# A change to a kernel

A Trainium2 kernel in Tile. Each change is traced through the code before it is run; then its result is given, and at the end why.

## The inputs

From the reference program:

~~~python
D_MODEL = 2048
BATCH = 1
SEQ = 512
DEPTH = 1
CHUNK = 64
N_MIXERS = 2
N_RWKV = (DEPTH + N_MIXERS - 1) // N_MIXERS
N_MAMBA = DEPTH // N_MIXERS
RWKV_HEAD = 64
RWKV_HEADS = D_MODEL // RWKV_HEAD
LORA_DECAY = 96
LORA_ICLR = 96
LORA_VALUE = 64
LORA_GATE = 256
GN_EPS = 64e-5
SSM_INNER = 2 * D_MODEL
SSM_HEAD = 64
SSM_HEADS = SSM_INNER // SSM_HEAD
SSM_GROUPS = 8
SSM_HPG = SSM_HEADS // SSM_GROUPS
SSM_STATE = 128
SSM_CONV = 4
SSM_BC = SSM_GROUPS * SSM_STATE
SSM_CONV_DIM = SSM_INNER + 2 * SSM_BC
SSM_PROJ = SSM_INNER + SSM_CONV_DIM + SSM_HEADS
FFN_HIDDEN = 5504
FFN_CONV = 3
RMS_EPS = 1e-6
N_MOD = 6
kernel_name = "rwkv7_mamba2_convffn_sandwich_adaln_trunk"
~~~

The reference program's inputs, by name, type and shape:

~~~text
x: float32 [1, 512, 2048]
c: float32 [1, 2048]
ada_w: float32 [2048, 12288]
ada_b: float32 [12288]
ada_table: float32 [1, 12288]
norm_mix_pre: float32 [1, 2048]
norm_mix_post: float32 [1, 2048]
norm_ffn_pre: float32 [1, 2048]
norm_ffn_post: float32 [1, 2048]
rwkv_mu: float32 [1, 6, 2048]
rwkv_w_rkv: float32 [1, 3, 2048, 2048]
rwkv_w0: float32 [1, 2048]
rwkv_w1: float32 [1, 2048, 96]
rwkv_w2: float32 [1, 96, 2048]
rwkv_a0: float32 [1, 2048]
rwkv_a1: float32 [1, 2048, 96]
rwkv_a2: float32 [1, 96, 2048]
rwkv_v0: float32 [0, 2048]
rwkv_v1: float32 [0, 2048, 64]
rwkv_v2: float32 [0, 64, 2048]
rwkv_g1: float32 [1, 2048, 256]
rwkv_g2: float32 [1, 256, 2048]
rwkv_k_k: float32 [1, 2048]
rwkv_k_a: float32 [1, 2048]
rwkv_r_k: float32 [1, 32, 64]
rwkv_ln_w: float32 [1, 2048]
rwkv_ln_b: float32 [1, 2048]
rwkv_w_o: float32 [1, 2048, 2048]
ssm_w_in: float32 [0, 2048, 10304]
ssm_conv_w: float32 [0, 4, 6144]
ssm_conv_b: float32 [0, 6144]
ssm_dt_bias: float32 [0, 64]
ssm_a_log: float32 [0, 64]
ssm_d: float32 [0, 64]
ssm_norm: float32 [0, 4096]
ssm_w_out: float32 [0, 4096, 2048]
ffn_w_in: float32 [1, 2048, 11008]
ffn_conv_w: float32 [1, 3, 11008]
ffn_conv_b: float32 [1, 11008]
ffn_w_out: float32 [1, 5504, 2048]
~~~

## The kernel

This version passes the check below. Parts that the changes do not touch are left out, as marked.

~~~python
from contextlib import ExitStack
import numpy as np
import concourse.bacc as bacc
import concourse.bass as bass
import concourse.tile as tile
from concourse import mybir
from concourse.bass_utils import run_bass_kernel_spmd
F32 = mybir.dt.float32
F32R = mybir.dt.float32r
AF = mybir.ActivationFunctionType
ALU = mybir.AluOpType
T = 512
P = 128
HD = 64
NC = T // HD
CH = 8
KAPPA = float(np.exp(-0.5))
RMS_EPS = 1e-6
GN_EPS = 64e-5
VEC_D = ["b0", "b1", "b2", "b3", "b4", "b5", "t0", "t1", "t2", "t3", "t4", "t5", "npre", "npost", "fpre", "fpost",
         "mu0", "mu1", "mu2", "mu3", "mu4", "mu5", "w0", "a0", "kk", "ka", "rk", "lnw", "lnb", "c"]
VI = {n: i for i, n in enumerate(VEC_D)}
class Cfg:
    def __init__(self, D, F, LW, LA, LG):
        self.D, self.F, self.LW, self.LA, self.LG = D, F, LW, LA, LG
        self.KT = D // P
        self.FT = F // P
        self.GT = LG // P
        self.units = plan(self)
        self.nchunks = -(-len(self.units) // CH)
def out_passes(kt):
    sizes = []
    while kt:
        s = 8 if kt >= 10 else (6 if kt >= 8 else min(kt, 2))
        sizes.append(s)
        kt -= s
    return sizes
def plan(g):
    KT, FT, GT = g.KT, g.FT, g.GT
    u = []
    nv0 = min(3, KT - 2) if KT > 2 else 0
    for kt in range(KT):
        u += [("w1", kt, 0), ("a1", kt, 0)] + [("g1", kt, j) for j in range(GT)]
# ... lines 44 to 55 left out
        if b:
            u += [("g2", j, b - 1) for j in range(GT)]
    u += [("g2", j, KT - 1) for j in range(GT)]
    u += [("wo", kt, b) for kt in range(KT) for b in (0, 1)]
    for b in range(2, KT):
        u += [("wo", kt, b) for kt in range(KT)]
    nf = min(2, FT)
    u += [("fi", kt, q * FT + j) for kt in range(KT) for j in range(nf) for q in (0, 1)]
    for j in range(nf, FT):
        u += [("fi", kt, q * FT + j) for q in (0, 1) for kt in range(KT)]
    b0 = 0
    for n in out_passes(KT):
        u += [("fo", f, b) for f in range(FT) for b in range(b0, b0 + n)]
        b0 += n
    return u
def consts():
    i = np.arange(P)
    col = {}
    parts = []
    def add(name, a):
        col[name] = (sum(p.shape[1] for p in parts), a.shape[1])
        parts.append(a.astype(np.float32))
    h, m = i // HD, i % HD
    j = np.arange(HD)
    add("id64", (m[:, None] == j[None]).astype(np.float32))
    add("bo", (h[:, None] == h[None]).astype(np.float32))
    add("bo64", (h[:, None] == h[None]) / 64.0)
    add("cen", np.eye(P) - (h[:, None] == h[None]) / 64.0)
    strict = (j[None] < m[:, None]).astype(np.float32)
    add("m1", np.concatenate([strict, np.ones((P, HD)), strict], 1))
    incl = (m[:, None] <= j[None]).astype(np.float32)
    one = np.ones((P, HD), np.float32)
    hA = (h == 0)[:, None]
    add("m2", np.concatenate([np.where(hA, one, incl), np.where(hA, incl, one)], 1))
    add("mq", np.concatenate([np.where(hA, one, incl), np.where(hA, incl, one)], 1))
    sc = np.ones((P, T), np.float32)
    sc[:, ::HD] = 0
    add("scan", sc)
    add("sel", (i % 32 == 0).astype(np.float32)[:, None])
    return np.concatenate(parts, 1), col
CONST, CCOL = consts()
def body(ctx, tc, g, ap):
    nc = tc.nc
    KT, FT, GT, D = g.KT, g.FT, g.GT, g.D
    V, S, G, PE = nc.vector, nc.scalar, nc.gpsimd, nc.tensor
    PSUM, DRAM = bass.MemoryType.PSUM, bass.MemoryType.DRAM
    cp = ctx.enter_context(tc.tile_pool(name="cp", bufs=1))
    wp = ctx.enter_context(tc.tile_pool(name="wp", bufs=1))
    pp = ctx.enter_context(tc.tile_pool(name="pp", bufs=1, space=PSUM))
    dp = ctx.enter_context(tc.tile_pool(name="dp", bufs=1, space=DRAM))
    def bank(i, shape=(P, T)):
        return pp.tile(list(shape), F32, tag=f"b{i}", name=f"bk{i}")
    def dram(name, shape):
        return dp.tile(list(shape), F32, tag=name, name=name)
    vec = cp.tile([P, len(VEC_D), KT], F32, name="vec")
    S.dma_start(vec, ap["vec"])
    fvec = cp.tile([P, 4, 2 * FT], F32, name="fvec")
    S.dma_start(fvec, ap["fvec"])
    ones = cp.tile([P, P], F32, name="ones")
    V.memset(ones, 1.0)
    def vc(name, kt):
        return vec[:, VI[name], kt:kt + 1]
    eps_r = cp.tile([P, 1], F32, name="eps_r")
    V.memset(eps_r, RMS_EPS)
    eps_g = cp.tile([P, 1], F32, name="eps_g")
    V.memset(eps_g, GN_EPS)
    bt = cp.tile([P, 6, KT], F32, name="bt")
    V.tensor_tensor(bt, vec[:, 0:6, :], vec[:, 6:12, :], ALU.add)
    oka = cp.tile([P, KT], F32, name="oka")
    V.tensor_scalar(oka, vec[:, VI["ka"], :], -1.0, 1.0, ALU.mult, ALU.add)
    csig = cp.tile([P, KT], F32, name="csig")
    S.activation(csig, vec[:, VI["c"], :], AF.Sigmoid)
    cs = cp.tile([P, KT], F32, name="cs")
    V.tensor_tensor(cs, csig, vec[:, VI["c"], :], ALU.mult)
    shm = cp.tile([P, KT], F32, name="shm")
    sm = cp.tile([P, KT], F32, name="sm")
    mods = {q: cp.tile([P, KT], F32, name=f"mod{q}") for q in (2, 3, 4, 5)}
    wst = {"load": 0, "split": 0, "use": 0, "raw": {}, "half": {}}
    def w_load():
        c = wst["load"]
        if c >= g.nchunks:
            return
        r = wp.tile([P, CH * P], F32, tag="wr", name="wr", bufs=3)
        nc.sync.dma_start(r, ap["w"][c])
        wst["raw"][c] = r
        wst["load"] = c + 1
    def w_split():
        h = wst["split"]
        c, o = h // 2, (h % 2) * (CH // 2) * P
        if c >= g.nchunks:
            return
        n = CH // 2 * P
        r = wst["raw"][c][:, o:o + n]
        hi = wp.tile([P, n], F32R, tag="wh", name="wh", bufs=4)
        lo = wp.tile([P, n], F32R, tag="wl", name="wl", bufs=4)
        S.copy(hi, r)
        V.tensor_tensor(lo, r, hi.bitcast(F32), ALU.subtract)
        wst["half"][h] = (hi, lo)
        wst["split"] = h + 1
    def unit(*key):
        i = wst["use"]
        assert g.units[i] == key, (i, g.units[i], key)
        h = i // (CH // 2)
        while wst["load"] < min(g.nchunks, h // 2 + 3):
            w_load()
        while wst["split"] <= min(2 * g.nchunks - 1, h + 2):
            w_split()
        hi, lo = wst["half"][h]
        o = (i % (CH // 2)) * P
        wst["use"] = i + 1
        return hi[:, o:o + P], lo[:, o:o + P]
    sides, fast, urgent = [], [], []
    nt = [0]
    def tick():
        nt[0] += 1
        for s in list(sides):
            for _ in range(2 if s in fast and nt[0] % 2 else 1):
                if s in urgent:
                    with tc.high_priority(HURRY):
                        end = next(s, "end")
                else:
                    end = next(s, "end")
                if end == "end":
                    sides.remove(s)
                    break
    def drain(*gens):
        while any(s in sides for s in gens):
            tick()
    def mm3(out, key, x, start, stop, m=P, kp=P):
        wh, wl = unit(*key)
        xh, xl = x
        PE.matmul(out, wh[0:kp, 0:m], xh[0:kp], start=start, stop=False)
        PE.matmul(out, wh[0:kp, 0:m], xl[0:kp], start=False, stop=False)
        PE.matmul(out, wl[0:kp, 0:m], xh[0:kp], start=False, stop=stop)
        tick()
    def split(pool, src, tag, bufs, parts=P, tagl=None):
        hi = pool.tile([P, T], F32R, tag=tag + "h", name=tag + "h", bufs=bufs)
        lo = pool.tile([P, T], F32R, tag=tag + "l", name=tag + "l", bufs=bufs)
        S.copy(hi[0:parts], src)
        V.tensor_tensor(lo[0:parts], src, hi[0:parts].bitcast(F32), ALU.subtract)
        return hi, lo
    def rstd(pool, acc, b, name):
        ps = bank(b)
        PE.matmul(ps, ones, acc, start=True, stop=True)
        return rstd_of(pool, ps, name)
    def rstd_of(pool, ps, name):
        r = pool.tile([P, T], F32, tag=name, name=name)
        S.activation(r, ps, AF.Ln, bias=eps_r, scale=1.0 / D)
        S.activation(r, r, AF.Exp, scale=-0.5)
        return r
    def exps(after, *acts):
        with tc.issue_after(after.ins):
            last = S.preload_act_table_set("natural_log_exp_and_others")
        for a in acts:
            with tc.issue_after(last.ins):
                last = S.activation(*a[0], **a[1])
        return last
    HURRY = 300
    XB = KT + 1
    xp = ctx.enter_context(tc.tile_pool(name="xp", bufs=1))
    early = ExitStack()
    kp_ = early.enter_context(tc.tile_pool(name="kcp", bufs=1))
    cst = kp_.tile([P, CONST.shape[1]], F32, name="cst")
    S.dma_start(cst, ap["cst"])
    def K(name):
        o, n = CCOL[name]
        return cst[:, o:o + n]
    lp = early.enter_context(tc.tile_pool(name="lp", bufs=1))
    d_th, d_al = dram("d_th", (P, T)), dram("d_al", (P, T))
    d_sg = [dram(f"d_sg{j}", (P, T)) for j in range(GT)]
    d_xk = [dram(f"d_xk{i}", (P, T)) for i in range(KT)]
    d_xr = [dram(f"d_xr{i}", (P, T)) for i in range(KT)]
    d_v = [dram(f"d_v{i}", (P, T)) for i in range(KT)]
    d_vt = [dram(f"d_vt{i}", (T, P)) for i in range(KT)]
    d_y = [dram(f"d_y{i}", (P, T)) for i in range(KT)]
    d_x1 = [dram(f"d_x1{i}", (P, T)) for i in range(KT)]
    hp_stack = ExitStack()
    hp = hp_stack.enter_context(tc.tile_pool(name="hp", bufs=1))
    h_t = [hp.tile([P, T + 1], F32, tag=f"h{k}", name=f"h{k}") for k in range(KT)]
    s1 = ExitStack()
    sp = s1.enter_context(tc.tile_pool(name="sp", bufs=1))
    crep = sp.tile([P, KT, 32], F32, name="crep")
    V.tensor_copy(crep, cs.unsqueeze(2).to_broadcast([P, KT, 32]))
    ada_q = {}
    def ada_load(kt):
        if kt < KT:
            hs = []
            hk = -(-KT // 2)
            for q in range(0, KT, hk):
                t = sp.tile([P, hk, 2 * P], F32, tag="ada", name="ada", bufs=3)
                n = min(hk, KT - q)
                nc.sync.dma_start(t[:, 0:n], ap["ada1"][kt, :, q:q + n])
                hs += [t[:, i] for i in range(n)]
            ada_q[kt] = hs
    acc = sp.tile([P, T], F32, name="acc")
    for kt in range(KT):
        nc.sync.dma_start(h_t[kt][:, 1:T + 1], ap["xT"][kt])
    ada_load(0)
    ada_load(1)
    for kt in range(KT):
# ... lines 256 to 258 left out
        else:
            sq = sp.tile([P, T], F32, tag="xn", name="sq", bufs=3)
            S.activation(sq, xt, AF.Square)
            V.tensor_tensor(acc, acc, sq, ALU.add)
    rs1 = rstd(sp, acc, 0, "rs1")
    def gemv(kt):
        if kt >= KT:
            return
        ps = bank(7)
        rows = ada_q.pop(kt)
        for q in range(KT):
            j = q % 4
            PE.matmul(ps[32 * j:32 * j + 32, 0:2 * P], crep[:, q], rows[q], start=q < 4, stop=q >= KT - 4)
        ev = sp.tile([P, 2 * P], F32, tag="ev", name="ev", bufs=2)
        n = min(4, KT) * 32
        S.copy(ev[0:n], ps[0:n, 0:2 * P])
        ada_q[("ev", kt)] = (ev, n)
    def gsel(kt):
        if kt >= KT:
            return
        ev, n = ada_q.pop(("ev", kt))
        ps = bank(7)
        for q in range(2):
            PE.matmul(ps[:, q:q + 1], ev[0:n, q * P:(q + 1) * P], K("sel")[0:n], start=True, stop=True)
        V.tensor_tensor(shm[:, kt:kt + 1], ps[:, 0:1], bt[:, 0, kt:kt + 1], ALU.add)
        V.tensor_tensor(sm[:, kt:kt + 1], ps[:, 1:2], bt[:, 1, kt:kt + 1], ALU.add)
        V.tensor_scalar(sm[:, kt:kt + 1], sm[:, kt:kt + 1], 1.0, vc("npre", kt), ALU.add, ALU.mult)
    def hslot():
        return (xp.tile([P, T], F32R, tag="xh", name="xh", bufs=XB), xp.tile([P, T], F32R, tag="xl", name="xl", bufs=XB))
    def split_to(hl, src):
        S.copy(hl[0], src)
        V.tensor_tensor(hl[1], src, hl[0].bitcast(F32), ALU.subtract)
        return hl
# ... lines 292 to 296 left out
    def pre(kt):
        if kt >= KT:
            return
        h = h_t[kt]
        xn = sp.tile([P, T], F32, tag="xn", name="xn", bufs=3)
        G.tensor_tensor(xn, h[:, 1:T + 1], rs1, ALU.mult)
        V.memset(h[:, 0:1], 0.0)
        S.activation(h[:, 1:T + 1], xn, AF.Identity, bias=shm[:, kt:kt + 1], scale=sm[:, kt:kt + 1])
        xxs[kt] = sp.tile([P, T], F32, tag="xx", name="xx", bufs=2)
        G.tensor_tensor(xxs[kt], h[:, 0:T], h[:, 1:T + 1], ALU.subtract)
# ... lines 307 to 311 left out
    for kt in range(KT):
# ... lines 313 to 315 left out
        def mixed(m):
            t = sp.tile([P, T], F32, tag="xm", name="xm", bufs=4)
            V.scalar_tensor_tensor(t, xx, vc(f"mu{m}", kt), h[:, 1:T + 1], ALU.mult, ALU.add)
            return t
# ... lines 320 to 332 left out
    for src, n, fn, dst in [(lbank[0], g.LW, AF.Tanh, d_th), (lbank[1], g.LA, AF.Copy, d_al)] + [
            (lbank[2 + j], P, AF.Sigmoid, d_sg[j]) for j in range(GT)]:
        t = sp.tile([P, T], F32, tag="xm", name="lr", bufs=4)
# ... lines 336 to 338 left out
    def ada_jobs(pool, vis, bk, pace, KS=2):
        QC = min(512, D)
        nb = QC // P
        todo = [(vi, q, k0) for vi in vis for q in range(D // QC) for k0 in range(0, KT, KS)]
        got = {}
        done = []
        def fetch(i):
            if i < len(todo):
                vi, q, k0 = todo[i]
                got[i] = pool.tile([P, KS, QC], F32, tag="js", name="js", bufs=2)
                nc.sync.dma_start(got[i], ap["ada2"][vi - 2, q, :, k0:k0 + KS])
        def finish():
            vi, q, a = done.pop()
            ps = bank(bk)
            for b in range(nb):
                PE.matmul(ps[:, b:b + 1], a[:, b * P:(b + 1) * P], ones[:, 0:1], start=True, stop=True)
            V.tensor_tensor(mods[vi][:, q * nb:(q + 1) * nb], ps[:, 0:nb], bt[:, vi, q * nb:(q + 1) * nb], ALU.add)
        fetch(0)
        fetch(1)
        yield
        t = 0
        for n, (vi, q, k0) in enumerate(todo):
            if k0 == 0:
                a = pool.tile([P, QC], F32, tag="ja", name="ja", bufs=1)
            w = got.pop(n)
            for i in range(KS):
                k = k0 + i
                if k == 0:
                    V.tensor_scalar(a, w[:, i], cs[:, k:k + 1], None, ALU.mult)
                else:
                    V.scalar_tensor_tensor(a, w[:, i], cs[:, k:k + 1], a, ALU.mult, ALU.add)
                if i == KS - 1:
                    fetch(n + 2)
                if k0 >= KT // 2 and done:
                    finish()
                t += 1
                yield
                if t % pace[0] < pace[1]:
                    yield
            if k0 + KS >= KT:
                done.append((vi, q, a))
        for _ in range(6):
            yield
        finish()
    vp_stack = ExitStack()
    vp = vp_stack.enter_context(tc.tile_pool(name="vp", bufs=1))
    def v_out(ps, b):
        vs = vp.tile([P, T], F32, tag="vs", name="vs", bufs=2)
        S.copy(vs, ps)
        G.dma_start(d_v[b], vs)
        yield
        tp = bank(2 + b % 2)
        for q in range(T // P):
            PE.matmul(tp[:, q * P:(q + 1) * P], vs[:, q * P:(q + 1) * P], K("cen"), start=True, stop=True)
        vt = vp.tile([P, T // P, P], F32, tag="vt", name="vt", bufs=2)
        V.tensor_copy(vt, tp.rearrange("p (q c) -> p q c", c=P))
        G.dma_start(d_vt[b].rearrange("(q p) c -> p q c", p=P), vt)
        yield
    def x_rest():
        for kt in range(KT):
            h = h_t[kt]
            xx = vp.tile([P, T], F32, tag="xx", name="xx", bufs=2)
            V.tensor_tensor(xx, h[:, 0:T], h[:, 1:T + 1], ALU.subtract)
            for m, d in ((1, d_xk), (0, d_xr)):
                t = vp.tile([P, T], F32, tag=f"xm{m}", name="xm", bufs=2)
                V.scalar_tensor_tensor(t, xx, vc(f"mu{m}", kt), h[:, 1:T + 1], ALU.mult, ALU.add)
                G.dma_start(d[kt], t)
                yield
    xrest = x_rest()
    sides.append(xrest)
    jobs = ada_jobs(vp, (4,), 7, (4, 1), 1)
# ... lines 410 to 413 left out
    def kinner(name, b, x, ps):
        for kt in range(KT):
            mm3(ps, (name, kt, b), x[kt], kt == 0, kt == KT - 1)
        return ps
# ... lines 418 to 426 left out
    def next_x(dst, x, kt):
        t = lp.tile([P, T], F32, tag="rl", name="rl", bufs=3)
        nc.sync.dma_start(t, dst[kt])
        x[kt] = split_to(hslot(), t)
    def kouter(name, blocks, banks, x, after=None):
        ps = [bank(b) for b in banks]
        for kt in range(KT):
            for i, b in enumerate(blocks):
                mm3(ps[i], (name, kt, b), x[kt], kt == 0, kt == KT - 1)
            if after:
                after(kt)
        return ps
# ... lines 439 to 444 left out
        for _ in o:
# ... lines 446 to 449 left out
    lop = early.enter_context(tc.tile_pool(name="lop", bufs=1))
    ip = early.enter_context(tc.tile_pool(name="ip", bufs=1))
    ss_stack = ExitStack()
    pool_of = [ss_stack.enter_context(tc.tile_pool(name="scn1", bufs=1))]
    def c2(tag, bufs=1, shape=(P, NC, HD)):
        return pool_of[0].tile(list(shape), F32, tag=tag, name=tag, bufs=bufs)
    BND = [c2(f"bnd{i}", 1, (P, NC, 3, HD)) for i in range(2)]
    AB = c2("Ab", 1, (P, NC, P))
# ... lines 458 to 461 left out
    def lora_load(name, d, n):
        t = lp.tile([P, T], F32, tag="rl", name="rl", bufs=3)
        nc.sync.dma_start(t[0:n], d[0:n])
        lor[name] = split(lop, t[0:n], "lo" + name[-1], 1, n)
    lora_load("w0", d_th, g.LW)
    lora_load("w1", d_al, g.LA)
    d_bnd = [dram(f"d_bnd{i}", (P, NC, 3, HD)) for i in range(KT)]
# ... lines 469 to 471 left out
    BP = 4 if KT % 4 == 0 else 2
    NB = KT // BP
    BLK = BP * 32
    d_tn = [dram(f"d_tn{i}", (BP, 2, 2, NC, 32, 32)) for i in range(NB)]
    d_tt = [dram(f"d_tt{i}", (BP, 2, 2, NC, 32, 32)) for i in range(NB)]
    HV = (slice(0, HD), slice(HD, P))
    def flat(t):
        return t.rearrange("p c i -> p (c i)")
    def stage1(p, kps, zps):
        kf = kps
        sw = c2("sw")
        S.activation(flat(sw), zps[0], AF.Sigmoid, bias=vc("w0", p))
        a = c2("a")
        S.activation(flat(a), zps[1], AF.Sigmoid, bias=vc("a0", p))
        sq = c2("sq")
# ... lines 487 to 492 left out
        E = c2("v", 2, (P, NC, HD + 1))
# ... lines 494 to 503 left out
        S.activation(rs, rs, AF.Exp, scale=-0.5)
        kp = c2("kp")
# ... lines 506 to 512 left out
        for i, hv in enumerate(HV):
            V.tensor_tensor(bnd[hv, :, 2 - 2 * i], kp[hv], Ei[hv], ALU.mult)
        yield
        for i, hv in enumerate(HV):
            V.scalar_tensor_tensor(AB[hv, :, HD - i * HD:P - i * HD], kk[hv], -1.0, E[hv, :, 0:HD], ALU.mult, ALU.mult)
        b = c2("cs")
        V.tensor_tensor(flat(b), flat(kk), flat(a), ALU.mult)
        for i, hv in enumerate(HV):
            V.tensor_tensor(bnd[hv, :, 2 * i], b[hv], Ei[hv], ALU.mult)
        G.dma_start(d_bnd[p], bnd)
        yield
        gs = c2("big", 1, (P, NC, 3 * HD))
        for c0 in range(0, NC, 2):
            gp = bank(5 + (c0 // 2) % 2, (P, 2, 3 * HD))
            for c in (c0, c0 + 1):
                PE.matmul(gp[:, c - c0], AB[:, c], bnd[:, c].rearrange("p s i -> p (s i)"), start=True, stop=True)
            V.tensor_tensor(gs[:, c0:c0 + 2], gp, K("m1").unsqueeze(1).to_broadcast([P, 2, 3 * HD]), ALU.mult)
            yield
        G.dma_start(d_gs[p], gs)
        yield
    def inverse(n):
        A = ip.tile([P, 32, 32], F32, tag="ia", name="ia")
        X = ip.tile([P, 32, 32], F32, tag="ix", name="ix")
        t = ip.tile([P, 32 * 8 + 16], F32, tag="it", name="it")
        for _ in range(8):
            yield
        for q in range(BP):
            for h in range(2):
                for d in range(2):
                    o = ((q * 2 + h) * 2 + d) * NC
                    f = 2 * HD * (1 - h) + d * 32
                    src = d_gs[n * BP + q][h * HD + d * 32:h * HD + d * 32 + 32, :, f:f + 32]
                    nc.sync.dma_start(A[o:o + NC], src.rearrange("t c j -> c t j"))
            yield
        V.memset(X[0:BLK], 0.0)
        Xf = X.rearrange("p i j -> p (i j)")
        V.memset(Xf[0:BLK, 0:1024:33], 1.0)
        for _ in range(8):
            yield
        for j in range(31):
            m, w = 31 - j, j + 1
            tv = t[0:BLK, 0:m * w].rearrange("p (i q) -> p i q", q=w)
            V.tensor_tensor(tv, A[0:BLK, j + 1:32, j:j + 1].to_broadcast([BLK, m, w]),
                            X[0:BLK, j:j + 1, 0:w].to_broadcast([BLK, m, w]), ALU.mult)
            V.tensor_tensor(X[0:BLK, j + 1:32, 0:w], X[0:BLK, j + 1:32, 0:w], tv, ALU.add)
            yield
# ... lines 559 to 563 left out
    def load_a(p):
        n, q = p // BP, p % BP
        rhs = c2("rhs", 1, (P, NC, P))
        ab = c2("sw", 1, (P, NC, 32))
        for i, hv in enumerate(HV):
            nc.sync.dma_start(rhs[hv], d_gs[p][hv, :, HD * i:HD * i + P])
            o = 2 * HD * (1 - i)
            nc.sync.dma_start(ab[i * HD + 32:i * HD + 64], d_gs[p][i * HD + 32:i * HD + 64, :, o:o + 32])
        tn = c2("tn", 1, (P, NC, 32))
        for h in range(2):
            nc.sync.dma_start(tn[h * HD:h * HD + 32], d_tn[n][q, h, 0].rearrange("c i j -> i c j"))
            for d in range(2):
                o = h * HD + d * 32
                nc.sync.dma_start(TT[o:o + 32, :, o:o + 32], d_tt[n][q, h, d].rearrange("c i j -> i c j"))
        return rhs, ab, tn
    def load_b(p):
        for i, hv in enumerate(HV):
            nc.sync.dma_start(BH[hv, :, HD - i * HD:P - i * HD], d_bnd[p][hv, :, 2 * i])
        E = c2("Ei")
        nc.sync.dma_start(E, d_e[p])
        kp = c2("kp")
        nc.sync.dma_start(kp, d_kp[p])
        sv = c2("sv", 1, (P, NC, 2, HD))
        vt = d_vt[p].rearrange("(c t) (h i) -> h t c i", t=HD, i=HD)
        nc.sync.dma_start(sv[HD:P, :, 0], vt[0])
        nc.sync.dma_start(sv[0:HD, :, 1], vt[1])
        return E, kp, sv
    def solve(p):
        rhs, ab, tn = ld_a.pop(p)
        up = bank(3, (P, NC, 32))
        us = c2("us", 1, (P, NC, 32))
        for c in range(NC):
            for h in range(2):
                lo = slice(h * HD + 32, h * HD + 64)
                PE.matmul(up[h * HD:h * HD + 32, c], ab[lo, c], TT[lo, c, lo], start=True, stop=True)
        S.copy(us[0:32], up[0:32])
        V.tensor_copy(us[64:96], up[64:96])
        yield
        yield
        wz = bank(3, (P, NC, 32))
        for c in range(NC):
            for h in range(2):
                hi = slice(h * HD, h * HD + 32)
                PE.matmul(wz[hi, c], tn[hi, c], us[hi, c], start=True, stop=True)
        S.copy(TT[0:32, :, 32:64], wz[0:32])
        V.tensor_copy(TT[64:96, :, 96:128], wz[64:96])
        yield
        yield
        for c0 in (0, 4):
            hb = bank(3, (P, 4, P))
            for c in range(c0, c0 + 4):
                PE.matmul(hb[:, c - c0], TT[:, c], rhs[:, c], start=True, stop=True)
            S.copy(LH[0][HV[1], c0:c0 + 4], hb[HV[1]])
            V.tensor_copy(LH[1][HV[0], c0:c0 + 4], hb[HV[0]])
            yield
        if p + 1 < KT:
            ld_a[p + 1] = load_a(p + 1)
    def stage2(p, rsb):
        E, kp, sv = ld_b.pop(p)
        v = c2("v")
        nc.sync.dma_start(v, d_v[p])
        el = c2("el", 1, (P, NC))
        V.tensor_copy(el, E[:, :, HD - 1])
        for i, hv in enumerate(HV):
            V.tensor_tensor(RI[hv, i], rsb[hv], E[hv], ALU.mult)
            S.copy(RH[i][hv, i], RI[hv, i])
        yield
        rkr = c2("sq")
        V.scalar_tensor_tensor(flat(rkr), flat(rsb), vc("rk", p), flat(kp), ALU.mult, ALU.mult)
        V.memset(sv[0:HD, 0, 0], 0.0)
        V.memset(sv[HD:P, 0, 1], 0.0)
        def gram(c0):
            gb = bank(4, (P, 4, 2, HD))
            for c in range(c0, c0 + 4):
                PE.matmul(gb[:, c - c0], BH[:, c], RI[:, :, c], start=True, stop=True)
            for i in range(2):
                o = HV[1 - i]
                V.tensor_tensor(RH[i][o, i, c0:c0 + 4], gb[o, :, i], K("m2")[o, i * HD:i * HD + HD].unsqueeze(1).to_broadcast([HD, 4, HD]), ALU.mult)
                S.copy(RH[i][o, 1 - i, c0:c0 + 4], gb[o, :, 1 - i])
        yield
        gram(0)
        yield
        yield
        gram(4)
        bb = bank(2)
        PE.matmul(bb, K("bo"), flat(rkr), start=True, stop=True)
        bv = c2("bv", 2)
        V.tensor_tensor(flat(bv), bb, flat(v), ALU.mult)
        yield
        qz = [c2(f"qz{h}", 1, (P, 2, NC, HD)) for h in range(2)]
        for c0 in (0, 4):
            qb = [bank(5, (P, 4, 2, HD)), bank(6, (P, 4, 2, HD))]
            for c in range(c0, c0 + 4):
                for i in range(2):
                    PE.matmul(qb[i][:, c - c0], LH[i][:, c], RH[i][:, :, c], start=True, stop=True)
                if c == c0 + 1:
                    yield
            for i in range(2):
                V.tensor_tensor(qz[i][:, 0, c0:c0 + 4], qb[i][:, :, i],
                                K("mq")[:, i * HD:i * HD + HD].unsqueeze(1).to_broadcast([P, 4, HD]), ALU.mult)
                S.copy(qz[i][:, 1, c0:c0 + 4], qb[i][:, :, 1 - i])
            yield
        nxt = None
        if p + 1 < KT:
            for i, hv in enumerate(HV):
                nc.sync.dma_start(LH[i][hv, :, HD - i * HD:P - i * HD], d_bnd[p + 1][hv, :, 2 - 2 * i])
            nxt = solve(p + 1)
        yp = bank(7)
        for c in range(NC):
            if c < NC - 1:
                sb = [bank(4, (P, HD)), bank(6, (P, HD))]
                for i, hv in enumerate(HV):
                    PE.matmul(sb[i][hv], qz[i][:, 1, c], sv[:, c, i], start=True, stop=True)
                S.activation(sv[0:HD, c + 1, 0], sb[0][0:HD], AF.Copy, scale=el[0:HD, c:c + 1])
                V.tensor_scalar(sv[HD:P, c + 1, 1], sb[1][HD:P], el[HD:P, c:c + 1], None, ALU.mult)
            for i, hv in enumerate(HV):
                PE.matmul(yp[hv, c * HD:(c + 1) * HD], sv[:, c, i], qz[i][:, 0, c], start=True, stop=True)
            if nxt:
                next(nxt, None)
            yield
        if nxt:
            for _ in nxt:
                pass
            ld_b[p + 1] = load_b(p + 1)
        tail = norm(p, yp, bv)
        next(tail)
        sides.append(tail)
        urgent.append(tail)
    def norm(p, yp, bv):
        sqy = c2("sqy")
        sqi = S.activation(flat(sqy), yp, AF.Square)
        yield
        vb = bank(2)
        PE.matmul(vb, K("bo64"), flat(sqy), start=True, stop=True)
        rs = c2("sqy")
        exps(sqi, ((flat(rs), vb, AF.Ln), dict(bias=eps_g)), ((rs, rs, AF.Exp), dict(scale=-0.5)))
        yield
        cen = rs
        V.scalar_tensor_tensor(flat(cen), yp, vc("lnw", p), flat(rs), ALU.mult, ALU.mult)
        V.scalar_tensor_tensor(flat(cen), flat(bv), vc("lnb", p), flat(cen), ALU.add, ALU.add)
        while p not in zgs:
            yield
        y = c2("y")
        V.tensor_tensor(flat(y), flat(cen), flat(zgs.pop(p)), ALU.mult)
        G.dma_start(d_y[p], flat(y))
        normed.add(p)
    def lora2(p):
        zw, za = bank(2), bank(3)
        mm3(zw, ("w2", 0, p), lor["w0"], True, True, kp=g.LW)
        mm3(za, ("a2", 0, p), lor["w1"], True, True, kp=g.LA)
        return zw, za
    inv = [inverse(n) for n in range(NB)]
    begun = set()
    def invert_ready(done):
        for n in range(NB):
            if n not in begun and done >= (n + 1) * BP:
                begun.add(n)
                sides.append(inv[n])
    s1_of = None
    for b in range(KT - 2):
        ps = bank(b % 2)
        for kt in range(KT):
            if kt == KT // 2:
                z = lora2(b)
            mm3(ps, ("k", kt, b), xk[kt], kt == 0, kt == KT - 1)
        if s1_of is not None:
            drain(s1_of)
        invert_ready(b)
        s1_of = stage1(b, ps, z)
        next(s1_of)
        sides.append(s1_of)
    if s1_of is not None:
        drain(s1_of)
    z = lora2(KT - 2)
    xr = [None] * KT
    pk = kouter("k", (KT - 2, KT - 1), (0, 1), xk, lambda kt: next_x(d_xr, xr, kt))
    s1_of = stage1(KT - 2, pk[0], z)
    next(s1_of)
    z = lora2(KT - 1)
    def last_two():
        yield from s1_of
        yield from stage1(KT - 1, pk[1], z)
    s1_last = last_two()
    sides.append(s1_last)
    fast.append(s1_last)
    for j in range(GT):
        lora_load("g" + str(j), d_sg[j], P)
    zgs = {}
    yx = [None] * KT
    def gate(p):
        zg = bank(1)
        for j in range(GT):
            mm3(zg, ("g2", j, p), lor["g" + str(j)], j == 0, j == GT - 1)
        zgs[p] = c2("zg", 2)
        S.copy(flat(zgs[p]), zg)
    ld_a, ld_b = {}, {}
    queue, normed = [], set()
    def s2_main():
        for p in range(KT):
            while not queue:
                yield
            yield from stage2(p, queue.pop(0))
    s2_all = s2_main()
    for b in range(KT):
        ps = bank(0 if b else 7)
        for kt in range(KT):
            mm3(ps, ("r", kt, b), xr[kt], kt == 0, kt == KT - 1)
            if b == KT - 1 and kt < KT - 3:
                next_x(d_y, yx, kt)
        if b:
            gate(b - 1)
        else:
            drain(s1_last)
            invert_ready(KT)
            ss_stack.close()
            pool_of[0] = ss_stack.enter_context(tc.tile_pool(name="scn2", bufs=1))
            jp = pool_of[0]
            TT = c2("tt", 1, (P, NC, P))
            V.memset(TT, 0.0)
            BH = c2("bh", 1, (P, NC, P))
            V.memset(BH, 0.0)
            RI = c2("ri", 1, (P, 2, NC, HD))
            LH = [c2(f"lh{i}", 1, (P, NC, P)) for i in range(2)]
            RH = [c2(f"rh{i}", 1, (P, 2, NC, HD)) for i in range(2)]
            for i, hv in enumerate(HV):
                idb = K("id64")[hv].unsqueeze(1).to_broadcast([HD, NC, HD])
                V.tensor_copy(LH[i][hv, :, i * HD:i * HD + HD], idb)
                V.tensor_copy(RH[i][hv, 1 - i], idb)
                V.tensor_copy(RI[hv, 1 - i], idb)
            drain(inv[0])
            ld_a[0], ld_b[0] = load_a(0), load_b(0)
            for i, hv in enumerate(HV):
                nc.sync.dma_start(LH[i][hv, :, HD - i * HD:P - i * HD], d_bnd[0][hv, :, 2 - 2 * i])
            for _ in solve(0):
                pass
            sides.append(s2_all)
            fast.append(s2_all)
            urgent.append(s2_all)
        drain(inv[min(b + 1, KT - 1) // BP])
        rsb = c2("rsb", 2)
        S.copy(flat(rsb), ps)
        queue.append(rsb)
    gate(KT - 1)
    po = [bank(0), bank(1)]
    for kt in range(KT):
        if kt + 2 < KT and yx[kt + 2] is None and kt + 3 < KT:
            next_x(d_y, yx, kt + 2)
        if kt == KT - 2:
            next_x(d_y, yx, kt)
        if kt == KT - 1:
            drain(s2_all)
            while len(normed) < KT:
                tick()
            next_x(d_y, yx, kt)
        for i in range(2):
            mm3(po[i], ("wo", kt, i), yx[kt], kt == 0, kt == KT - 1)
    ss_stack.close()
    early.close()
    os_ = ExitStack()
    op = os_.enter_context(tc.tile_pool(name="op", bufs=1))
    gm, sf, gf = (cp.tile([P, KT], F32, name=n) for n in ("gm", "sf", "gf"))
    V.tensor_scalar(sf, mods[4], 1.0, None, ALU.add)
    V.tensor_tensor(sf, sf, vec[:, VI["fpre"], :], ALU.mult)
    yo = [None] * KT
    def block_out(pool, b, ps, acc, dst, scale, tag="osq"):
        S.activation(dst, ps, AF.Copy, scale=scale)
        if b == 0:
            S.activation(acc, ps, AF.Square)
        else:
            sq = pool.tile([P, T], F32, tag=tag, name="osq", bufs=2)
            S.activation(sq, ps, AF.Square)
            V.tensor_tensor(acc, acc, sq, ALU.add)
    jobs = ada_jobs(op, (3, 2), 7, (8, 7), 1)
    sides.append(jobs)
    acc1 = op.tile([P, T], F32, name="acc1")
    for b in range(KT):
        ps = po[b] if b < 2 else kinner("wo", b, yx, bank(2 + b % 2))
        yo[b] = op.tile([P, T], F32, tag=f"yo{b}", name="yo")
        block_out(op, b, ps, acc1, yo[b], 1.0)
    drain(jobs)
    V.tensor_tensor(gm, mods[2], vec[:, VI["npost"], :], ALU.mult)
    rs2 = rstd(op, acc1, 4, "rs2")
    s2p = bank(5)
    for kt in range(KT):
        xt = op.tile([P, T], F32, tag="xt", name="xt", bufs=6)
        nc.sync.dma_start(xt, ap["xT"][kt])
        V.scalar_tensor_tensor(yo[kt], yo[kt], gm[:, kt:kt + 1], rs2, ALU.mult, ALU.mult)
        V.tensor_tensor(yo[kt], yo[kt], xt, ALU.add)
        G.dma_start(d_x1[kt], yo[kt])
        sq = op.tile([P, T], F32, tag="osq", name="osq", bufs=2)
        S.activation(sq, yo[kt], AF.Square)
        PE.matmul(s2p, ones, sq, start=kt == 0, stop=kt == KT - 1)
    rs3 = rstd_of(op, s2p, "rs3")
    h2 = []
    for kt in range(KT):
        t = op.tile([P, T], F32, tag="ht", name="ht", bufs=2)
        V.tensor_tensor(t, yo[kt], rs3, ALU.mult)
        u = op.tile([P, T], F32, tag="hu", name="hu", bufs=2)
        S.activation(u, t, AF.Identity, bias=mods[3][:, kt:kt + 1], scale=sf[:, kt:kt + 1])
        h2.append(split_to(hslot(), u))
    os_.close()
    ap_ = ctx.enter_context(tc.tile_pool(name="actp", bufs=1))
    act = [None] * FT
    def conv(ps, c, tag):
        u = ap_.tile([P, T], F32, tag=tag, name=tag, bufs=2)
        S.activation(u, ps, AF.Identity, bias=fvec[:, 3, c:c + 1], scale=fvec[:, 2, c:c + 1])
        V.scalar_tensor_tensor(u[:, 1:T], ps[:, 0:T - 1], fvec[:, 1, c:c + 1], u[:, 1:T], ALU.mult, ALU.add)
        V.scalar_tensor_tensor(u[:, 2:T], ps[:, 0:T - 2], fvec[:, 0, c:c + 1], u[:, 2:T], ALU.mult, ALU.add)
        return u
    def hidden(j, pg, pv):
        ug = conv(pg, j, "ug")
        S.activation(ug, ug, AF.Silu)
        uv = conv(pv, FT + j, "uv")
        act[j] = ap_.tile([P, T], F32, tag=f"act{j}", name="act")
        V.tensor_tensor(act[j], ug, uv, ALU.mult)
    nf = min(2, FT)
    pf = [bank(i) for i in range(2 * nf)]
    for kt in range(KT):
        for j in range(nf):
            for q in range(2):
                mm3(pf[2 * j + q], ("fi", kt, q * FT + j), h2[kt], kt == 0, kt == KT - 1)
    for j in range(nf):
        hidden(j, pf[2 * j], pf[2 * j + 1])
    nb = 4
    jobs = ada_jobs(ap_, (5,), 7, (8, 7), 1)
    sides.append(jobs)
    for j in range(nf, FT):
        pq = []
        for q in range(2):
            ps = bank(nb % 7)
            nb += 1
            pq.append(kinner("fi", q * FT + j, h2, ps))
        hidden(j, *pq)
    drain(jobs)
    V.tensor_tensor(gf, mods[5], vec[:, VI["fpost"], :], ALU.mult)
    acc2 = ap_.tile([P, T], F32, name="acc2")
    fo = [None] * KT
    b0 = 0
    for n in out_passes(KT):
# ... lines 903 to 912 left out
        for i in range(n):
            b = b0 + i
            fo[b] = xp.tile([P, T], F32, tag="xh" if b % 2 else "xl", name="fo", bufs=XB)
# ... lines 916 to 918 left out
    for kt in range(KT):
        xt = ap_.tile([P, T], F32, tag=f"act{kt % FT}", name="x1t")
# ... lines 921 to 924 left out
WMAP = [("w1", "rwkv_w1"), ("a1", "rwkv_a1"), ("g1", "rwkv_g1"), ("w2", "rwkv_w2"), ("a2", "rwkv_a2"), ("g2", "rwkv_g2"),
        ("wo", "rwkv_w_o"), ("fi", "ffn_w_in"), ("fo", "ffn_w_out")]
def layout(x):
    D, F = x["x"].shape[-1], x["ffn_w_out"].shape[1]
    g = Cfg(D, F, x["rwkv_w1"].shape[2], x["rwkv_a1"].shape[2], x["rwkv_g1"].shape[2])
    KT, FT = g.KT, g.FT
    w = {s: x[n][0] for s, n in WMAP}
    w["r"], w["k"], w["v"] = x["rwkv_w_rkv"][0]
    tiles = np.zeros((g.nchunks * CH, P, P), np.float32)
# ... lines 934 to 953 left out
def kernel(**inputs):
    g, arrays = layout({n: np.asarray(v) for n, v in inputs.items()})
    nc = bacc.Bacc("TRN2", target_bir_lowering=False, num_devices=1)
    ap = {n: nc.dram_tensor(n, v.shape, mybir.dt.from_np(v.dtype), kind="ExternalInput").ap() for n, v in arrays.items()}
    ap["out"] = nc.dram_tensor("out", (g.KT, P, T), F32, kind="ExternalOutput").ap()
    with tile.TileContext(nc, schedule_with_timeline_sim=True) as tc:
        with ExitStack() as ctx:
            body(ctx, tc, g, ap)
    r = run_bass_kernel_spmd(nc, [arrays], core_ids=[0])
    out = r.results[0]["out"]
    return np.ascontiguousarray(out.reshape(g.D, T).T)[None]
~~~

## The check

Each version is built for the chip and then run in the instruction-level simulator with its race detector on. The run must end, and the outputs must be finite and agree with the reference within bounds. A version can fail by a data race, a semaphore race, a deadlock, NaN or inf, wrong values, a read of memory that it has not written, or a refusal by the build. The simulator fills memory that was never written with NaN and refuses most reads of bytes that still belong to an earlier tile. Tile gives a tile its slot at its first write; tiles of one tag take their slots in the order in which the code first writes them, while other ready work may be reordered; a deadlock over slots is found when the kernel is built.

## Change 1, to the kernel above

~~~diff
--- before.py
+++ after.py
@@ -56,7 +56,9 @@
         if b:
             u += [("g2", j, b - 1) for j in range(GT)]
     u += [("g2", j, KT - 1) for j in range(GT)]
-    u += [("wo", kt, b) for kt in range(KT) for b in (0, 1)]
+    w0 = min(6, KT // 2)
+    u += [("wo", kt, b) for b in (0, 1) for kt in range(w0)]
+    u += [("wo", kt, b) for kt in range(w0, KT) for b in (0, 1)]
     for b in range(2, KT):
         u += [("wo", kt, b) for kt in range(KT)]
     nf = min(2, FT)
@@ -87,7 +89,8 @@
     one = np.ones((P, HD), np.float32)
     hA = (h == 0)[:, None]
     add("m2", np.concatenate([np.where(hA, one, incl), np.where(hA, incl, one)], 1))
-    add("mq", np.concatenate([np.where(hA, one, incl), np.where(hA, incl, one)], 1))
+    add("mq0", np.concatenate([np.where(hA, one, incl), one], 1))
+    add("mq1", np.concatenate([one, np.where(hA, incl, one)], 1))
     sc = np.ones((P, T), np.float32)
     sc[:, ::HD] = 0
     add("scan", sc)
@@ -211,6 +214,7 @@
                 last = S.activation(*a[0], **a[1])
         return last
     HURRY = 300
+    URG = False
     XB = KT + 1
     xp = ctx.enter_context(tc.tile_pool(name="xp", bufs=1))
     early = ExitStack()
@@ -583,11 +587,15 @@
         nc.sync.dma_start(E, d_e[p])
         kp = c2("kp")
         nc.sync.dma_start(kp, d_kp[p])
-        sv = c2("sv", 1, (P, NC, 2, HD))
-        vt = d_vt[p].rearrange("(c t) (h i) -> h t c i", t=HD, i=HD)
-        nc.sync.dma_start(sv[HD:P, :, 0], vt[0])
-        nc.sync.dma_start(sv[0:HD, :, 1], vt[1])
-        return E, kp, sv
+        return E, kp
+    def load_v(p, h):
+        t = svs[h] = c2(f"sv{h}", 1, (P, NC // 2, 2, HD))
+        vt = d_vt[p][h * T // 2:(h + 1) * T // 2].rearrange("(c t) (h i) -> h t c i", t=HD, i=HD)
+        nc.sync.dma_start(t[HD:P, :, 0], vt[0])
+        nc.sync.dma_start(t[0:HD, :, 1], vt[1])
+        if h == 0:
+            V.memset(t[0:HD, 0, 0], 0.0)
+            V.memset(t[HD:P, 0, 1], 0.0)
     def solve(p):
         rhs, ab, tn = ld_a.pop(p)
         up = bank(3, (P, NC, 32))
@@ -597,7 +605,7 @@
                 lo = slice(h * HD + 32, h * HD + 64)
                 PE.matmul(up[h * HD:h * HD + 32, c], ab[lo, c], TT[lo, c, lo], start=True, stop=True)
         S.copy(us[0:32], up[0:32])
-        V.tensor_copy(us[64:96], up[64:96])
+        S.copy(us[64:96], up[64:96])
         yield
         yield
         wz = bank(3, (P, NC, 32))
@@ -605,7 +613,7 @@
             for h in range(2):
                 hi = slice(h * HD, h * HD + 32)
                 PE.matmul(wz[hi, c], tn[hi, c], us[hi, c], start=True, stop=True)
-        S.copy(TT[0:32, :, 32:64], wz[0:32])
+        V.tensor_copy(TT[0:32, :, 32:64], wz[0:32])
         V.tensor_copy(TT[64:96, :, 96:128], wz[64:96])
         yield
         yield
@@ -613,82 +621,96 @@
             hb = bank(3, (P, 4, P))
             for c in range(c0, c0 + 4):
                 PE.matmul(hb[:, c - c0], TT[:, c], rhs[:, c], start=True, stop=True)
-            S.copy(LH[0][HV[1], c0:c0 + 4], hb[HV[1]])
-            V.tensor_copy(LH[1][HV[0], c0:c0 + 4], hb[HV[0]])
+            cp_ = V.tensor_copy if c0 else S.copy
+            cp_(LH[0][HV[1], c0:c0 + 4], hb[HV[1]])
+            cp_(LH[1][HV[0], c0:c0 + 4], hb[HV[0]])
+            yield
             yield
         if p + 1 < KT:
             ld_a[p + 1] = load_a(p + 1)
-    def stage2(p, rsb):
-        E, kp, sv = ld_b.pop(p)
-        v = c2("v")
-        nc.sync.dma_start(v, d_v[p])
-        el = c2("el", 1, (P, NC))
-        V.tensor_copy(el, E[:, :, HD - 1])
-        for i, hv in enumerate(HV):
-            V.tensor_tensor(RI[hv, i], rsb[hv], E[hv], ALU.mult)
-            S.copy(RH[i][hv, i], RI[hv, i])
-        yield
-        rkr = c2("sq")
-        V.scalar_tensor_tensor(flat(rkr), flat(rsb), vc("rk", p), flat(kp), ALU.mult, ALU.mult)
-        V.memset(sv[0:HD, 0, 0], 0.0)
-        V.memset(sv[HD:P, 0, 1], 0.0)
-        def gram(c0):
-            gb = bank(4, (P, 4, 2, HD))
-            for c in range(c0, c0 + 4):
-                PE.matmul(gb[:, c - c0], BH[:, c], RI[:, :, c], start=True, stop=True)
-            for i in range(2):
-                o = HV[1 - i]
-                V.tensor_tensor(RH[i][o, i, c0:c0 + 4], gb[o, :, i], K("m2")[o, i * HD:i * HD + HD].unsqueeze(1).to_broadcast([HD, 4, HD]), ALU.mult)
-                S.copy(RH[i][o, 1 - i, c0:c0 + 4], gb[o, :, 1 - i])
-        yield
-        gram(0)
-        yield
-        yield
-        gram(4)
-        bb = bank(2)
-        PE.matmul(bb, K("bo"), flat(rkr), start=True, stop=True)
-        bv = c2("bv", 2)
-        V.tensor_tensor(flat(bv), bb, flat(v), ALU.mult)
-        yield
-        qz = [c2(f"qz{h}", 1, (P, 2, NC, HD)) for h in range(2)]
-        for c0 in (0, 4):
-            qb = [bank(5, (P, 4, 2, HD)), bank(6, (P, 4, 2, HD))]
-            for c in range(c0, c0 + 4):
+    def transfer():
+        for p in range(KT):
+            while not queue:
+                yield
+            while p >= 2 and p - 2 not in bonused:
+                yield
+            rsb = queue.pop(0)
+            E, kp = ld_b.pop(p)
+            v = c2("v")
+            nc.sync.dma_start(v, d_v[p])
+            el = c2("el", 2, (P, NC))
+            V.tensor_copy(el, E[:, :, HD - 1])
+            for i, hv in enumerate(HV):
+                V.tensor_tensor(RI[hv, i], rsb[hv], E[hv], ALU.mult)
+                S.copy(RH[i][hv, i], RI[hv, i])
+            yield
+            rkr = c2("sq")
+            V.scalar_tensor_tensor(flat(rkr), flat(rsb), vc("rk", p), flat(kp), ALU.mult, ALU.mult)
+            taken.add(p)
+            yield
+            for c0 in (0, 4):
+                gb = bank(3, (P, 4, 2, HD))
+                for c in range(c0, c0 + 4):
+                    PE.matmul(gb[:, c - c0], BH[:, c], RI[:, :, c], start=True, stop=True)
                 for i in range(2):
-                    PE.matmul(qb[i][:, c - c0], LH[i][:, c], RH[i][:, :, c], start=True, stop=True)
-                if c == c0 + 1:
+                    o = HV[1 - i]
+                    V.tensor_tensor(RH[i][o, :, c0:c0 + 4].rearrange("p q c i -> p c q i"), gb[o],
+                                    K("m2")[o].rearrange("p (q i) -> p q i", i=HD).unsqueeze(1).to_broadcast([HD, 4, 2, HD]), ALU.mult)
+                yield
+                yield
+            grammed.add(p)
+            bb = bank(2)
+            PE.matmul(bb, K("bo"), flat(rkr), start=True, stop=True)
+            bv = c2("bv", 2)
+            V.tensor_tensor(flat(bv), bb, flat(v), ALU.mult)
+            yield
+            qzs = [None, None]
+            for h in range(2):
+                while at[0] < 8 * (p - 1) + 4 + 4 * h:
                     yield
-            for i in range(2):
-                V.tensor_tensor(qz[i][:, 0, c0:c0 + 4], qb[i][:, :, i],
-                                K("mq")[:, i * HD:i * HD + HD].unsqueeze(1).to_broadcast([P, 4, HD]), ALU.mult)
-                S.copy(qz[i][:, 1, c0:c0 + 4], qb[i][:, :, 1 - i])
-            yield
-        nxt = None
-        if p + 1 < KT:
-            for i, hv in enumerate(HV):
-                nc.sync.dma_start(LH[i][hv, :, HD - i * HD:P - i * HD], d_bnd[p + 1][hv, :, 2 - 2 * i])
-            nxt = solve(p + 1)
-        yp = bank(7)
-        for c in range(NC):
-            if c < NC - 1:
-                sb = [bank(4, (P, HD)), bank(6, (P, HD))]
+                qzs[h] = [c2(f"qz{i}{h}", 1, (P, 2, NC // 2, HD)) for i in range(2)]
+                for i in range(2):
+                    qb = bank(4 + i, (P, 4, 2, HD))
+                    for c in range(4):
+                        PE.matmul(qb[:, c], LH[i][:, 4 * h + c], RH[i][:, :, 4 * h + c], start=True, stop=True)
+                    V.tensor_tensor(qzs[h][i].rearrange("p q c i -> p c q i"), qb,
+                                    K(f"mq{i}").rearrange("p (q i) -> p q i", i=HD).unsqueeze(1).to_broadcast([P, 4, 2, HD]), ALU.mult)
+                    yield
+                ready[(p, h)] = (qzs[h], el, bv)
+            if p + 1 < KT:
                 for i, hv in enumerate(HV):
-                    PE.matmul(sb[i][hv], qz[i][:, 1, c], sv[:, c, i], start=True, stop=True)
-                S.activation(sv[0:HD, c + 1, 0], sb[0][0:HD], AF.Copy, scale=el[0:HD, c:c + 1])
-                V.tensor_scalar(sv[HD:P, c + 1, 1], sb[1][HD:P], el[HD:P, c:c + 1], None, ALU.mult)
-            for i, hv in enumerate(HV):
-                PE.matmul(yp[hv, c * HD:(c + 1) * HD], sv[:, c, i], qz[i][:, 0, c], start=True, stop=True)
-            if nxt:
-                next(nxt, None)
-            yield
-        if nxt:
-            for _ in nxt:
-                pass
-            ld_b[p + 1] = load_b(p + 1)
-        tail = norm(p, yp, bv)
-        next(tail)
-        sides.append(tail)
-        urgent.append(tail)
+                    nc.sync.dma_start(LH[i][hv, :, HD - i * HD:P - i * HD], d_bnd[p + 1][hv, :, 2 - 2 * i])
+                ld_b[p + 1] = load_b(p + 1)
+                yield from solve(p + 1)
+    def chain():
+        for p in range(KT):
+            yp = bank((1, 7)[p % 2])
+            for c in range(NC):
+                while (p, c // 4) not in ready:
+                    yield
+                qz, el, bv = ready[(p, c // 4)]
+                sv, q = svs[c // 4][:, c % 4], c % 4
+                if c < NC - 1:
+                    sb = bank(6, (P, HD))
+                    for i, hv in enumerate(HV):
+                        PE.matmul(sb[hv], qz[i][:, 1 - i, q], sv[:, i], start=True, stop=True)
+                    sn = svs[(c + 1) // 4][:, (c + 1) % 4]
+                    for i, hv in enumerate(HV):
+                        if c % 2:
+                            V.tensor_scalar(sn[hv, i], sb[hv], el[hv, c:c + 1], None, ALU.mult)
+                        else:
+                            S.activation(sn[hv, i], sb[hv], AF.Copy, scale=el[hv, c:c + 1])
+                for i, hv in enumerate(HV):
+                    PE.matmul(yp[hv, c * HD:(c + 1) * HD], sv[:, i], qz[i][:, i, q], start=True, stop=True)
+                at[0] += 1
+                if c % 4 == 3 and p + 1 < KT:
+                    load_v(p + 1, c // 4)
+                yield
+                yield
+            tail = norm(p, yp, bv)
+            next(tail)
+            sides.append(tail)
+            urgent.append(tail)
     def norm(p, yp, bv):
         sqy = c2("sqy")
         sqi = S.activation(flat(sqy), yp, AF.Square)
@@ -701,6 +723,7 @@
         cen = rs
         V.scalar_tensor_tensor(flat(cen), yp, vc("lnw", p), flat(rs), ALU.mult, ALU.mult)
         V.scalar_tensor_tensor(flat(cen), flat(bv), vc("lnb", p), flat(cen), ALU.add, ALU.add)
+        bonused.add(p)
         while p not in zgs:
             yield
         y = c2("y")
@@ -751,19 +774,17 @@
     zgs = {}
     yx = [None] * KT
     def gate(p):
-        zg = bank(1)
+        while len(normed) < p - 1:
+            tick()
+        zg = bank(2)
         for j in range(GT):
             mm3(zg, ("g2", j, p), lor["g" + str(j)], j == 0, j == GT - 1)
         zgs[p] = c2("zg", 2)
         S.copy(flat(zgs[p]), zg)
     ld_a, ld_b = {}, {}
-    queue, normed = [], set()
-    def s2_main():
-        for p in range(KT):
-            while not queue:
-                yield
-            yield from stage2(p, queue.pop(0))
-    s2_all = s2_main()
+    queue, normed, bonused, taken, grammed = [], set(), set(), set(), set()
+    svs, at, ready = [None, None], [0], {}
+    s2_a, s2_b = transfer(), chain()
     for b in range(KT):
         ps = bank(0 if b else 7)
         for kt in range(KT):
@@ -796,22 +817,36 @@
                 nc.sync.dma_start(LH[i][hv, :, HD - i * HD:P - i * HD], d_bnd[0][hv, :, 2 - 2 * i])
             for _ in solve(0):
                 pass
-            sides.append(s2_all)
-            fast.append(s2_all)
-            urgent.append(s2_all)
+            load_v(0, 0)
+            load_v(0, 1)
+            sides.extend((s2_a, s2_b))
+            if URG:
+                urgent.extend((s2_a, s2_b))
         drain(inv[min(b + 1, KT - 1) // BP])
+        while len(taken) < b - 1:
+            tick()
         rsb = c2("rsb", 2)
         S.copy(flat(rsb), ps)
         queue.append(rsb)
     gate(KT - 1)
-    po = [bank(0), bank(1)]
-    for kt in range(KT):
+    po = [bank(0), None]
+    w0 = min(6, KT // 2)
+    for kt in range(w0):
+        if yx[kt] is None:
+            next_x(d_y, yx, kt)
+        mm3(po[0], ("wo", kt, 0), yx[kt], kt == 0, False)
+    while len(grammed) < KT:
+        tick()
+    po[1] = bank(3)
+    for kt in range(w0):
+        mm3(po[1], ("wo", kt, 1), yx[kt], kt == 0, False)
+    for kt in range(w0, KT):
         if kt + 2 < KT and yx[kt + 2] is None and kt + 3 < KT:
             next_x(d_y, yx, kt + 2)
         if kt == KT - 2:
             next_x(d_y, yx, kt)
         if kt == KT - 1:
-            drain(s2_all)
+            drain(s2_a, s2_b)
             while len(normed) < KT:
                 tick()
             next_x(d_y, yx, kt)
@@ -833,7 +868,7 @@
             sq = pool.tile([P, T], F32, tag=tag, name="osq", bufs=2)
             S.activation(sq, ps, AF.Square)
             V.tensor_tensor(acc, acc, sq, ALU.add)
-    jobs = ada_jobs(op, (3, 2), 7, (8, 7), 1)
+    jobs = ada_jobs(op, (3, 2), 7, (4, 0), 1)
     sides.append(jobs)
     acc1 = op.tile([P, T], F32, name="acc1")
     for b in range(KT):
~~~

### Trace

**Step 1. Hunks in order.**
- `plan`: "wo" columns 0 and 1 reordered for the first `w0` tiles.
- `consts`: "mq" split into "mq0" and "mq1", 128 more columns.
- `URG = False`.
- `load_b` loses `sv`; new `load_v` uses tags sv0 and sv1.
- `solve`: copies change engine, and each half yields twice.
- `stage2` becomes `transfer` (banks 3, 2, 4, 5) and `chain` (banks 1/7 and 6); `el` has bufs 2, and qz becomes four half tiles.
- `norm` adds to `bonused`.
- `gate`: bank 1 becomes bank 2, with a wait on `normed`.
- Main loop: two side generators, out of `fast`; a wait on `taken`.
- "wo" start: `po[1] = bank(3)` after `grammed`.
- `ada_jobs` pace (4, 0).

**Step 2. Unit order.** KT = 16, so w0 = 6. The plan gives b = 0 for kt 0..5, then b = 1 for kt 0..5, then pairs for 6..15. The code issues six `mm3(po[0]...)`, six `mm3(po[1]...)`, then `for kt in range(w0, KT)` with i in 0, 1. No side calls `mm3`, so `assert g.units[i] == key` holds. Starts occur only at kt == 0 and stops only at kt == 15, each group alone in its bank.

**Step 3. Masks and layout.** For RH, `o = HV[1 - i]`. With i = 0, rows 64–127 take m2 block 0 = incl and block 1 = one; the old code masked q = i and copied q = 1 - i. With i = 1, rows 0–63 give one and incl, again the same. mq0 masks q = 0 and leaves q = 1; mq1 masks q = 1. Output reads `qz[i][:, i, q]` (masked) and state reads `qz[i][:, 1 - i, q]` (plain), matching the old slots 0 and 1.

Is the four-axis `tensor_tensor` legal? The RH output is partition plus [64,4],[512,2],[1,64], three free dims; qz has [64,4],[256,2],[1,64]. The Trainium skill's page on VectorE operands gives this instruction three 3-D patterns, and its SBUF page counts partitions separately. Each has one PSUM input. Legal.

**Step 4. State tiles.** sv0 and sv1 hold four chunks each. At c = 3, `sn = svs[1][:, 0]`, this pair's second half, loaded at c = 7 of the previous pair. `load_v(p + 1, 0)` follows c = 3's last reads of half 0. DMAs fill [HD:P, :, 0] and [0:HD, :, 1]; the other quarters are written by `sn[hv, i]`, chunk 0 by the memsets. At c = 7 no next state is formed. Every quarter is written before `sv[:, i]` reads it.

**Step 5. Tick counts.** Could `next_x(d_y, yx, kt)` at b = 15 be traced before `norm(kt)` writes `d_y[kt]`? Nothing in that loop waits, so the steps must be counted. `transfer` yields 2 (RI, rkr), 4 (gram), 1 (bb), 2 + 2 (qz), 8 (solve) = 19 per pair. With pair 0 starting at tick 1, pair p starts at 19p + 1.

`ready[(p, 0)]` is set on its tenth step, and `chain` follows in the same tick, two ticks per chunk: chunk 7 at 24, norm begun at 26. The tail's next two calls give `normed` at 19p + 28. The `at` tests pass: half 0 of p+1 is asked at relative tick 27 and chunk 3 was at 16; half 1 is asked at 29 and chunk 7 was at 24.

Main iterations cost 16 + 2 = 18 ticks, so iteration 14 ends by tick 252. At b = 15 the read for kt comes at 253 + kt: kt = 0 at 253 (norm 28), kt = 11 at 264 (norm 237), kt = 12 at 265 (norm 256). `kt < KT - 3` stops there. Margin is nine ticks, and extra waits only help. The reads stand behind their writes.

**Step 6. Later reads of d_y.** `gate(15)` waits for `normed` ≥ 14, tick 275, and ends at 277. po[0] ends at 283; `grammed` reaches 16 about 292; po[1] ends about 298. kt = 11 loads 13 (normed 275), kt = 12 at about 310 loads 14 (normed 294). kt = 14 loads 14 again. kt = 15 follows `drain` and the `normed` loop.

**Step 7. Do the Python waits end?** `gate(p)` needs norms 0..p-2, whose `zgs` were made by earlier gates. `taken` ≥ b-1 needs pair b-2, already queued. `transfer` p needs `bonused` p-2, which does not wait for `zgs`. All advance.

**Step 8. Inverses.** `load_a(p + 2)` runs at the end of transfer p. The earliest use of inv[3] is load_a(12), near tick 210; inv[3] starts before tick 1 and shows about 51 yields, part of it left out. inv[1] and inv[2] began during the k loop. Written in time on the printed lines.

**Step 9. PSUM tags.** Bank 2 carries zg, bb and vb. A tick inside `gate`'s `mm3` can trace bb or vb after zg's first write but before its copy. The newer tile then waits for zg. Does zg wait for it? Its remaining work needs weights, `lor`, and the zgs slot of p-2, whose reader was traced before by the `normed` wait. No cycle.

Bank 3: gram and solve alternate inside one generator, and po[1] comes after the last gram. Bank 6: both `sb` halves are read by one engine, then released. The two matmuls share rows and differ in column tile, which the Trainium skill's PSUM page allows in one bank. Banks 1 and 7: yp of p+2 follows norm(p)'s reads. Bank 1 previously held pk[1], drained with `s1_last`.

**Step 10. SBUF slots.** qz half h of p+1 is written only after `at` ≥ 8p + 4 + 4h, when those chunks' reads are traced. `el` and `bv` of p+2 follow `bonused` p, hence their last readers. rsb of b follows `taken` of b-2. E, kp and BH are reloaded after their last reads. LH and RH are rewritten by the same generator that reads them, so Tile orders them.

**Step 11. Space.** scn2 sums to 72,768 bytes. cp 4,768, wp 28,672, xp 69,632, cst 6,148, rl 6,144, lop 16,384, ip 9,280 total 213,796, above about 208 KiB. Correction: tags "lo" + name[-1] make w0/g0 and w1/g1 share, so lop is 8,192 and the sum is 205,604. Growth is 544 bytes; about 7,000 remain on the visible lines.

**Step 12. Rest.** ScalarE and VectorE copies in `solve` have legal PSUM inputs and SBUF outputs with equal start partitions. Pace (4, 0) makes `t % 4 < 0` false, removing idle yields only. b = 3's `bank(3)` follows block_out of po[1].

**Step 13. Forecast.** No fault was found. The riskiest access is the unguarded read of `d_y[12]` at b = 15; `normed.add(p)` for pair 12 falls at tick 256, after its `G.dma_start(d_y[p], flat(y))`, before the read at 265. Residual risk lies in left-out lines and slot scheduling. A pass is expected.

Verdict before the run: it passes the check (chance of passing: 82 in 100).

### Result

The version passed the check.

## Why change 1 passed

A near version deadlocked:

~~~text
DeadlockException: Deadlock detected!
Tile bk3_10440 (needed by I-10441, InstMatmult from kernel.py::612) is waiting for a slot of tag 'b3' of pool 'pp' (bufs=1); all of that tag's slots are held by bk3_10389.
Tile wr_10944 (needed by I-10945, InstDMACopy from kernel.py::139) is waiting for a slot of tag 'wr' (without tag= or offset=, a tile's tag is its name) of pool 'wp' (bufs=3); all of that tag's slots are held by wr_10715, wr_10820, wr_10880.
[cut]
~~~

From that version to this one (the hunks that bear on the fault; 2 others are left out):

~~~diff
--- before.py
+++ after.py
@@ -57,5 +57,7 @@
             u += [("g2", j, b - 1) for j in range(GT)]
     u += [("g2", j, KT - 1) for j in range(GT)]
-    u += [("wo", kt, b) for kt in range(KT) for b in (0, 1)]
+    w0 = min(6, KT // 2)
+    u += [("wo", kt, b) for b in (0, 1) for kt in range(w0)]
+    u += [("wo", kt, b) for kt in range(w0, KT) for b in (0, 1)]
     for b in range(2, KT):
         u += [("wo", kt, b) for kt in range(KT)]
@@ -656,4 +659,5 @@
                 yield
                 yield
+            grammed.add(p)
             bb = bank(2)
             PE.matmul(bb, K("bo"), flat(rkr), start=True, stop=True)
@@ -779,5 +783,5 @@
         S.copy(flat(zgs[p]), zg)
     ld_a, ld_b = {}, {}
-    queue, normed, bonused, taken = [], set(), set(), set()
+    queue, normed, bonused, taken, grammed = [], set(), set(), set(), set()
     svs, at, ready = [None, None], [0], {}
     s2_a, s2_b = transfer(), chain()
@@ -826,6 +830,16 @@
         queue.append(rsb)
     gate(KT - 1)
-    po = [bank(0), bank(3)]
-    for kt in range(KT):
+    po = [bank(0), None]
+    w0 = min(6, KT // 2)
+    for kt in range(w0):
+        if yx[kt] is None:
+            next_x(d_y, yx, kt)
+        mm3(po[0], ("wo", kt, 0), yx[kt], kt == 0, False)
+    while len(grammed) < KT:
+        tick()
+    po[1] = bank(3)
+    for kt in range(w0):
+        mm3(po[1], ("wo", kt, 1), yx[kt], kt == 0, False)
+    for kt in range(w0, KT):
         if kt + 2 < KT and yx[kt + 2] is None and kt + 3 < KT:
             next_x(d_y, yx, kt + 2)
~~~

Bank 3 is one PSUM slot, shared by gram, `solve` and the second output accumulator. An accumulator keeps it until kt = 15, and `yx[15]` needs `norm(15)`, hence every remaining gram and solve. The code therefore must trace the last side use of bank 3 before `po[1]` is first written. `while len(grammed) < KT:` does that: `solve(15)` runs inside pair 14, before pair 15's grams, and after `grammed.add(15)` no bank 3 tile is left for the sides. Six `mm3` calls into `po[0]` (three matmuls each) fill the time, and the reordered `plan` lets them take weights without column 1.

The near version used `po = [bank(0), bank(3)]` and wrote both from kt = 0. By the trace's tick count, that falls between `up` and `wz` of `solve(15)`. The message shows an `InstMatmult`, I-10441, waiting for `b3`; likely this is `wz`, and the holder bk3_10389 likely is `po[1]`. `wz` waits for `po[1]`, whose end waits for `wz` through `d_y[15]`. The `wr` wait is likely secondary, weights stuck behind the stalled products. The rule, bufs=1 per tag with slots given in code order, comes from the message and the check.

On a chip. No chip run of this version is shown, and a pass in the simulator leaves that open.

The trace in hindsight. The forecast was right. Step 9 holds the deciding fact, "po[1] comes after the last gram", and step 6 gives the ticks, but neither names the cycle through `yx[15]`; step 13 picks the read of `d_y[12]` as the riskiest instead.

Step 11, "cp 4,768": the printed cp tiles up to `mods` take 4,832 bytes, since the two eps tiles, each padded to 32, add 64, and `gm`, `sf` and `gf` add 192; the total becomes almost 206,000 and about 7,000 remain.

Step 8 rests partly on left-out lines of `inverse`. The result settles the doubts over space and slots for this build, and over the `d_y` reads in the simulator.

To carry over. When a long accumulation takes a single-slot PSUM tag that side generators still use, check that their last use of it is traced before the accumulator's first write if the accumulation's later operands depend on them.
